# A change to a kernel

A Trainium2 kernel in raw Bass. Each change is traced through the code before it is run; then its result is given, and at the end why.

## The inputs

From the reference program:

~~~python
D_MODEL = 1024
BATCH = 1
SEQ = 1024
DEPTH = 1
GDN_HEADS = 4
GDN_HEAD_DIM = 128
GDN_WIDTH = GDN_HEADS * GDN_HEAD_DIM
CONV_WIDTH = 4
CHUNK = 64
SWA_HEADS = 8
SWA_HEAD_DIM = 64
SWA_WIDTH = SWA_HEADS * SWA_HEAD_DIM
DILATED_PATTERNS = ((128, 1), (512, 4), (2048, 16))
NUM_BUCKETS = 32
MAX_DISTANCE = 2048
MIX_WIDTH = GDN_WIDTH + SWA_WIDTH
IN_SIZES = (GDN_WIDTH, GDN_WIDTH, GDN_WIDTH, GDN_WIDTH, GDN_HEADS, GDN_HEADS,
            SWA_WIDTH, SWA_WIDTH, SWA_WIDTH)
IN_COLS = sum(IN_SIZES)
D_FF = ((-(-8 * D_MODEL // 3)) + 255) // 256 * 256
RMS_EPS = 1e-6
DEPTH_2 = 2
GRID_W = 64
CTX_LEN = 256
HEAD_DIM = 64
RWKV_HEADS = 6
GQA_Q_HEADS = 6
GQA_KV_HEADS = 2
GQA_REP = GQA_Q_HEADS // GQA_KV_HEADS
NA_HEADS = 4
RWKV_W = RWKV_HEADS * HEAD_DIM
GQA_W = GQA_Q_HEADS * HEAD_DIM
GQA_KV_W = GQA_KV_HEADS * HEAD_DIM
NA_W = NA_HEADS * HEAD_DIM
D_MIX = RWKV_W + GQA_W + NA_W
DECAY_RANK = 32
ICLR_RANK = 32
D_IN = sum(_SPLIT_SIZES)
Q_BLOCK = 128
NA_WIN_ROWS = 8
def setup_inputs(seed=0):
    out = dict(first_inputs(seed))
    for name, value in second_inputs(seed + 1).items():
        if name != "x":
            out[name + "_2"] = value
    return out
def setup_inputs(seed=0):
    import zlib
    import numpy as np
    out = dict(_drawn_inputs(seed))
    spreads = {}
    factors = {'ctx_2': 8.0,
     'c_ctx_2': 5.988,
     'b_mod_2': 8.0,
     'decay_w2_2': 8.0,
     'iclr_a0_2': 3.223,
     'iclr_a2_2': 2.901,
     'rwkv_k_k_2': 28.338,
     'rwkv_k_a_2': 8.0,
     'rwkv_gn_g_2': 8.0,
     'rwkv_gn_b_2': 64.0,
     'gqa_q_norm_2': 8.0,
     'gqa_k_norm_2': 8.0,
     'na_rpb_2': 64.0,
     'ln_b_2': 4.155}
    for name, (base, spread) in spreads.items():
        noise = np.random.default_rng([zlib.crc32(name.encode()), seed]).standard_normal(out[name].shape)
        drawn = base * np.exp(spread * noise) if base else spread * noise
        out[name] = __import__('jax').numpy.asarray(drawn.astype(out[name].dtype))
    for name, factor in factors.items():
        out[name] = (out[name] * factor).astype(out[name].dtype)
    return out
~~~

## The kernel

This version passes the check below. Parts that the changes do not touch are left out, as marked.

~~~python
import math
import numpy as np
import concourse.bass as bass
from concourse import mybir
from concourse.alu_op_type import AluOpType as ALU
F32 = mybir.dt.float32
F32R = mybir.dt.float32r
I32 = mybir.dt.int32
ACT = mybir.ActivationFunctionType
AX = mybir.AxisListType
BIG = 1.0e30
class Lane:
    LAG = {"s_pe": 90.0, "s_act": 140.0, "s_dve": 140.0, "s_pool": 90.0}
    WINDOW = 3413.0
    def __init__(self, nc, name, engine, step=1):
        self.name = name
        self.sem = nc.alloc_semaphore(name)
        self.e = engine
        self.step = step
        self.n = 0
        self.seen = {}
        self.clock = 0.0
        self.spent = 0.0
        self.when = [0.0]
        self.fence = None
        self.window, self.streamed, self.slow = 0, 0.0, 2.0
    def wait(self, *tokens):
        for t in tokens:
            if t is None:
                continue
            if isinstance(t, list):
                self.wait(*t)
                continue
            lane, value = t
            at = lane.when[value // lane.step]
            if at > self.clock:
                self.clock = at + (200.0 if self.name == "s_pe" else 0.0)
            if value > self.seen.get(lane.name, 0):
                self.seen[lane.name] = value
                self.e.wait_ge(lane.sem, value)
    def price(self, op, args, kw):
        name = op.__name__
        size = lambda a: math.prod(a.shape[1:])
        if self.name == "s_pe":
            return self.stream(name, args[0].dtype, args[1].dtype, size(args[0]), args[1].shape)
        n = max(size(a) for a in args if hasattr(a, "shape"))
        if self.name == "s_act":
            return 0.833 * n + (60.0 if name == "copy" else 185.0)
        if self.name == "s_dve":
            quick = name in ("tensor_copy", "tensor_scalar") and self.in_sbuf(args[0]) and self.in_sbuf(args[1])
            return (0.52 if quick else 1.042) * n + 75.0
        return (0.833 if name == "tensor_scalar" else 1.8) * n + 160.0 if args[-1] != ALU.pow else 164.0 * n + 300.0
# ... lines 53 to 66 left out
    def in_sbuf(self, ap):
        return ap.tensor.name != "P"
    def spend(self, op, args, kw):
        c = self.price(op, args, kw)
        self.clock += c
        self.spent += c
    def run(self, waits, op, *args, **kw):
        self.wait(*waits, self.fence)
        self.fence = None
        ins = op(*args, **kw)
        ins.then_inc(self.sem, self.step)
        self.n += self.step
        self.spend(op, args, kw)
        self.when.append(self.clock + self.LAG[self.name])
        return (self, self.n)
    def quiet(self, waits, op, *args, **kw):
        self.wait(*waits)
        op(*args, **kw)
        self.spend(op, args, kw)
    def last(self):
        return (self, self.n)
class Slot:
    step = 16
    def __init__(self, nc, name):
        self.name = name
        self.sem = nc.alloc_semaphore(name)
        self.n = 0
        self.when = [0.0]
    def start(self, lane, waits, out, in_):
        lane.wait(*waits)
        lane.e.dma_start(out, in_).then_inc(self.sem, 16)
        self.n += 16
        lane.clock += 50.0
        self.when.append(max(lane.clock, self.when[-1]) + 2200.0 + 4 * math.prod(out.shape) / 180.0)
        return (self, self.n)
    def last(self):
        return (self, self.n)
class Space:
    def __init__(self, base, size):
        self.at, self.end = (base + 7) // 8 * 8, base + size
    def take(self, n):
        a = self.at
        self.at += (n + 7) // 8 * 8
        assert self.at <= self.end, (self.at, self.end)
        return a
class Banks:
    def __init__(self, ids):
        self.ids = ids
        self.free = {b: [] for b in ids}
        self.at = 0
    def take(self):
        b = self.ids[self.at % len(self.ids)]
        self.at += 1
        return b, self.free[b]
    def release(self, b, *tokens):
        self.free[b] = list(tokens)
class Ring:
    def __init__(self, places):
        self.places = places
        self.free = [[] for _ in places]
        self.at = 0
    def take(self):
        i = self.at % len(self.places)
        self.at += 1
        return i, self.places[i], self.free[i]
    def release(self, i, *tokens):
        self.free[i] = list(tokens)
class Core:
    WORDS = 53104
    def __init__(self, nc):
        self.nc = nc
        self.PE = Lane(nc, "s_pe", nc.tensor)
# ... lines 139 to 143 left out
        self.M = nc.alloc_sbuf_tensor("M", [128, self.WORDS], F32)
        self.base = base
        self.rounded = []
        self.P = nc.alloc_psum_tensor("P", [128, 4096], F32)
        self.stores = []
        self.slots = {}
    def sb(self, at, n, p0=0, p1=128):
        return self.M[p0:p1, at:at + n]
    def round_here(self, *places):
        for at, n in places:
            t = self.nc.alloc_sbuf_tensor_at(f"R{len(self.rounded)}", [128, n], F32R, offset=self.base + 4 * at)
            self.rounded.append((at, n, t))
        return places[0][0]
    def sr(self, at, n):
        for a, size, t in reversed(self.rounded):
            if a <= at and at + n <= a + size:
                return t[:, at - a:at - a + n]
        raise ValueError((at, n))
    def sr3(self, at, a, b):
        return self.sr(at, a * b).rearrange("p (a b) -> p a b", b=b)
    def srf(self, at, n):
        return self.sr(at, n).bitcast(F32)
    def sb3(self, at, a, b, p0=0, p1=128, step=None):
        if step is None or step == b:
            return self.M[p0:p1, at:at + a * b].rearrange("p (a b) -> p a b", b=b)
        return self.M[p0:p1, at:at + a * step].rearrange("p (a b) -> p a b", b=step)[:, :, 0:b]
    def ps(self, bank, n=512, off=0, p0=0, p1=128):
        return self.P[p0:p1, bank * 512 + off:bank * 512 + off + n]
    def now(self):
        return [self.PE.last(), self.AC.last(), self.DV.last(), self.PO.last()]
    def slot(self, name):
        if name not in self.slots:
            self.slots[name] = Slot(self.nc, name)
        return self.slots[name]
    def store(self, slot, waits, out, in_):
        t = slot.start(self.SP, waits, out, in_)
        if slot not in self.stores:
            self.stores.append(slot)
        return t
    def finish(self):
        for s in self.stores:
            self.SP.wait(s.last())
class Weights:
    def __init__(self, k, name, units, raw, pair, unit_words, begin):
# ... lines 188 to 201 left out
    def views(self, i):
        _, kt, n = self.units[i]
        at = self.pair[i % len(self.pair)]
        return self.k.sr3(at, kt, n), self.k.sr3(at + self.words, kt, n)
    def fetch(self, upto):
        while self.dmas <= min(upto, len(self.units) - 1):
            i = self.dmas
            src, kt, n = self.units[i]
            r = i % len(self.raw)
            waits = self.begin if i < len(self.raw) else [self.split_at[i - len(self.raw)]]
            self.landed[i] = self.slots[r].start(self.k.SP, waits, self.k.sb3(self.raw[r], kt, n), src)
            self.dmas += 1
# ... lines 214 to 226 left out
    def get(self, i):
        self.split(i + len(self.pair) - 1)
        self.fetch(self.splits - 1 + len(self.raw))
        hi, lo = self.views(i)
        return hi, lo, self.split_at[i]
def product(k, out, lhs, rhs, kts, waits):
    PE = k.PE
    PE.wait(*waits)
    for i in range(kts):
        lh, ll = lhs(i)
        rh, rl = rhs(i)
        PE.quiet([], PE.e.matmul, out, lh, rh, start=(i == 0), stop=False)
        PE.quiet([], PE.e.matmul, out, lh, rl, start=False, stop=False)
        if i < kts - 1:
            PE.quiet([], PE.e.matmul, out, ll, rh, start=False, stop=False)
    return PE.run([], PE.e.matmul, out, ll, rh, start=False, stop=True)
C_ID, C_ONE, C_UT, C_PA, C_PB, C_ML = 0, 128, 256, 384, 512, 640
C_WORDS = C_ML + 14 * 128
def constants():
    i, j = np.arange(128)[:, None], np.arange(128)[None, :]
    parts = [i == j, i >= 0, i <= j, (j > i) * BIG, (j < i) * -BIG]
    for m in (1, 2, 4, 8, 16, 32, 64):
        low = (i // m % 2 == 1) & (j // m == i // m - 1)
        parts += [low, low.T]
    return np.concatenate([np.broadcast_to(p, (128, 128)).astype(np.float32) for p in parts], axis=1)
GH, GD, NT, NC = 4, 128, 1024, 8
V_CONV, V_ON, V_GPRE, V_GFFN, V_ALOG, V_DT = 0, 48, 49, 57, 65, 69
V1_WORDS = 73
def vec1(conv_w, onorm_g, g_mix_pre, g_ffn_pre, a_log, dt_bias):
    wide = lambda a: np.broadcast_to(a, (128, a.shape[-1]))
    return np.concatenate([
        conv_w[0].T.reshape(12, 128, 4).transpose(1, 0, 2).reshape(128, 48), onorm_g[0][:, None],
        g_mix_pre[0].reshape(8, 128).T, g_ffn_pre[0].reshape(8, 128).T, wide(a_log), wide(dt_bias)], axis=1)
# ... lines 260 to 273 left out
def load_norm_transpose(k, src_tiles, gains, hT, ntok, begin, xbuf, scratch, small, banks, name):
    AC, DV, PE, PO = k.AC, k.DV, k.PE, k.PO
    done = []
    n = len(src_tiles)
    for g in range(0, n, 4):
# ... lines 279 to 292 left out
        for kt in range(8):
            b, free = banks.take()
            PE.wait(t2, *free)
            for i in range(g, g + c):
                o = (PE.run if i == g + c - 1 else PE.quiet)(
# ... lines 298 to 307 left out
def block1_project(k, m, A, scr):
    AC, DV, PE, PO = k.AC, k.DV, k.PE, k.PO
# ... lines 310 to 312 left out
    def unit(kind, c0, n, what):
        units.append((w_in[:, c0:c0 + n].rearrange("(t p) n -> p t n", p=128), 8, n))
        kinds.append((kind, what))
# ... lines 316 to 324 left out
    W = Weights(k, "w1_", units, m.raw, m.pair, 2112, [])
# ... lines 326 to 340 left out
    for L in (PE, AC, DV, PO):
        L.wait(k.const_ready, k.vec_ready)
    k.round_here(*[(m.hT + i * NT, NT) for i in range(16)])
    hready = load_norm_transpose(k, tiles, m.vec + V_GPRE, m.hT, NT, [z], [m.qkv + 1024 * i for i in range(8)],
                                 m.u[0] + 3, m.small, banks, "h1")
    xdone = k.now()
    H = lambda kt, a, n: (k.sr(m.hT + kt * NT + a, n), k.sr(m.hT + (8 + kt) * NT + a, n))
    U = Ring(m.u)
    for i in range(2):
        U.release(i, xdone)
    ST = Ring(m.stage)
# ... lines 352 to 411 left out
def wide(ap, n):
    return ap.unsqueeze(2).broadcast_to([ap.shape[0], ap.shape[1], n])
def times(ap, n):
    return ap.unsqueeze(1).broadcast_to([ap.shape[0], n, ap.shape[1]])
class GdnSmall:
    def __init__(self, s):
        self.a = {n: s.take(32) for n in ("x", "nx", "e", "u", "d", "iu", "ln", "g", "beta", "G", "eG",
                                          "rk", "rq", "ssk", "ssq", "sV", "sA", "sX", "so", "sK", "egc", "oss")}
        self.ea = s.take(4)
def gdn_smalls(k, m, sm, bank):
    AC, DV, PE, PO = k.AC, k.DV, k.PE, k.PO
# ... lines 423 to 449 left out
def gdn_prepare(k, m, sm, ready, h, F, banks, out):
    AC, DV, PE, PO = k.AC, k.DV, k.PE, k.PO
# ... lines 452 to 526 left out
def side(ap, m, second):
    if len(ap.shape) == 2:
        return ap.rearrange("p (b x) -> p b x", x=2 * m)[:, :, second * m:second * m + m]
    return ap.rearrange("p i (b x) -> p i b x", x=2 * m)[:, :, :, second * m:second * m + m]
def inverse(k, A, T, R, Z, n, m0, m1, ready, banks, F, want, step=128):
    AC, DV, PE, PO = k.AC, k.DV, k.PE, k.PO
# ... lines 533 to 574 left out
def inverse_start(k, A, T, R, Z, n, ready, banks, step=128):
    AC, DV, PE, PO = k.AC, k.DV, k.PE, k.PO
# ... lines 577 to 588 left out
def gdn_chain(k, m, sm, heads, Fs, ready, banks, X, done):
    AC, DV, PE, PO = k.AC, k.DV, k.PE, k.PO
    col = lambda n, h, c: k.sb(sm.a[n] + 4 * c + h, 1)
    S = [X["S0"], X["S1"]]
# ... lines 593 to 596 left out
    for c in range(8):
# ... lines 598 to 616 left out
            t = PE.run([tv, free["S"]], PE.e.matmul, k.ps(bS, 128, 128 * i), k.sb(Fs[i]["K"] + 128 * c, 128), k.sb(X["v"] + 128 * i, 128), start=True, stop=True)
# ... lines 618 to 625 left out
        for i, h in enumerate(heads):
            o = k.ps(bO, 128, 128 * i)
            if c:
                PE.quiet([free["O"]], PE.e.matmul, o, k.sb(m.qkv + h * NT + 128 * c, 128), k.sb(s0 + 128 * i, 128), start=True, stop=False)
            t = PE.run([free["O"]], PE.e.matmul, o, k.sb(Fs[i]["Mq"] + 128 * c, 128), k.sb(X["v"] + 128 * i, 128), start=(c == 0), stop=True)
        for i, h in enumerate(heads):
# ... lines 632 to 641 left out
def gdn_output(k, m, sm, h, F, ready, banks):
    AC, DV, PE, PO = k.AC, k.DV, k.PE, k.PO
# ... lines 644 to 662 left out
def gdn(k, m, sm, space, begin, banks_prep):
# ... lines 664 to 668 left out
    X = {"S0": space.take(256), "S1": space.take(256), "x": space.take(256), "v": space.take(256), "sq": space.take(128), "begin": begin}
    for hp in range(2):
        Fs, out = [], {}
        for i in range(2):
            F = dict(keep[i], **tmp)
# ... lines 674 to 676 left out
            yield from gdn_prepare(k, m, sm, ready, 2 * hp + i, F, banks_prep, out)
            begin = begin + F["inv"] + [k.now()]
            Fs.append(F)
        done = []
        X["begin"] = begin
        yield from gdn_chain(k, m, sm, [2 * hp, 2 * hp + 1], Fs, out, banks_prep.ids[0:3], X, done)
        for b in banks_prep.ids:
            banks_prep.release(b, k.now())
        for i in range(2):
            yield from gdn_output(k, m, sm, 2 * hp + i, Fs[i], done, banks_prep)
        begin = [k.now()]
def distance_tables(rel_bias):
    d = np.arange(128)[:, None] + 896 - np.arange(1024)[None, :]
    count = (d >= 0) * ((d <= 128).astype(int) + ((d % 4 == 0) & (d <= 512)) + (d % 16 == 0))
    far = np.maximum(d, 1).astype(np.float32)
    log_b = 16 + (np.log(far / 16) / math.log(2048 / 16) * 16).astype(np.int32)
    bucket = np.where(d < 16, np.maximum(d, 0), np.minimum(log_b, 31))
    mask = np.where(count > 0, np.log(np.maximum(count, 1)), -BIG).astype(np.float32)
    return bucket, mask
def dilated(k, m, A, scr, space, begin, mix, banks_s, banks_t, bank_o, name):
    AC, DV, PE, PO, SP = k.AC, k.DV, k.PE, k.PO, k.SP
# ... lines 698 to 700 left out
    S = Ring([space.take(1024) for _ in range(2)])
    PT = Ring([space.take(1024) for _ in range(2)])
    st = space.take(64)
    O = Ring([space.take(128) for _ in range(2)])
# ... lines 705 to 711 left out
    def load(hp):
        tb = []
        for h in range(2):
            t = slots[f"b{h}"].start(SP, [bias_free[h]], k.sb(bias[h], 1024), A["dbias"][2 * hp + h])
            tb.append(PO.run([t, tmask], PO.e.tensor_tensor, k.sb(bias[h], 1024), k.sb(bias[h], 1024), k.sb(mask, 1024), ALU.add))
        tq = slots["q"].start(SP, [qk_free, k.spilled], k.sb(qk, 1024), scr["qb"][hp])
        tk = slots["k"].start(SP, [], k.sb(qk + 1024, 1024), scr["kb"][hp])
        tv = slots["v"].start(SP, [v_free], k.sb3(V, 8, 128), scr["vb"][:, :, 128 * hp:128 * hp + 128])
        got.update(b=tb, q=tq, k=tk, v=tv)
    P = {}
# ... lines 722 to 742 left out
        P[n] = dict(r=r, at=at, p=t, w=w, ss=ss, v=got["v"])
# ... lines 744 to 777 left out
    def outputs(n):
        hp, i, h = items[n]
        x = P[n]
        t = PE.run([x["o"], bfree[0]], PE.e.transpose, k.ps(bank_o, 128, 256), k.sb(x["oat"], 128), k.ident)
        O.release(x["or"], t)
        hi, lo = mix[hp]
        a = AC.run([t, begin], AC.e.copy, k.sr(hi + 128 * i, 128), k.ps(bank_o, 128, 256))
        d = DV.run([a], DV.e.tensor_tensor, k.sr(lo + 128 * i, 128), k.ps(bank_o, 128, 256), k.srf(hi + 128 * i, 128), ALU.subtract)
        bfree[0] = [d]
        k.mix_ready[4 + hp] = d
    N = len(items)
# ... lines 789 to 802 left out
NEVER = 1.0e12
class On:
    def __init__(self, lane, *tokens):
        self.lane, self.tokens = lane, list(tokens)
def ready_at(tokens):
    if isinstance(tokens, list):
        return max([ready_at(t) for t in tokens] + [0.0])
    if isinstance(tokens, float):
        return tokens
    return tokens[0].when[tokens[1] // tokens[0].step] if tokens else 0.0
# ... lines 813 to 819 left out
        before = [(l.spent, l.n) for l in lanes]
# ... lines 821 to 834 left out
def weave(k, *streams):
    for _ in woven(k, *streams):
        pass
def rms_rows(k, src, tok, st, scratch, n=1):
    AC, DV, PO = k.AC, k.DV, k.PO
    t = AC.run([tok, AC.last()], AC.e.activation, k.sb(scratch, 1024), k.sb(src, 1024), ACT.Square, accum_out=k.sb(st, 1))
    t = DV.run([t], DV.e.tensor_scalar, k.sb(st + 1, 1), k.sb(st, 1), 1.0 / 1024, 1e-6, ALU.mult, ALU.add)
    return PO.run([t], PO.e.tensor_tensor, k.sb(st + 2, 1), k.sb(st + 1, 1), k.neghalf, ALU.pow)
def out1(k, m, A, scr, mixA, begin, banks):
    AC, DV, PE, PO, SP = k.AC, k.DV, k.PE, k.PO, k.SP
# ... lines 845 to 847 left out
    Y = Ring([s.take(1024) for _ in range(2)])
# ... lines 849 to 851 left out
    W = Weights(k, "wo_", [(A["w_out"][i].rearrange("p (t n) -> p t n", n=256), 8, 256) for i in range(4)], m.raw2, pair, 2048, begin)
# ... lines 853 to 879 left out
GROUPS = [(0, 5), (5, 10), (10, 14), (14, 18), (18, 22)]
def ffn(k, m, A, scr, begin, banks):
    AC, DV, PE, PO, SP = k.AC, k.DV, k.PE, k.PO, k.SP
# ... lines 883 to 899 left out
    W = Weights(k, "wf_", units, raw, pair, 2048, [begin])
    tiles = [lambda i=i: k.x1_ready[i] for i in range(8)]
    hT = {"hi": hi_at, "lo": lo_at}
    z = k.now()
    hready = norm_transpose_pair(k, m, x1, tiles, m.vec + V_GFFN, hi_at, lo_at, fT, [begin], banks)
    H = lambda kt, a, n: (k.sr(hi_at + kt * NT + a, n), k.sr(lo_at + kt * NT + a, n))
    T = Ring(tmp)
# ... lines 907 to 910 left out
    for i in range(len(kinds)):
# ... lines 912 to 948 left out
        yield
    m.ffn_done = k.now()
    gp, scratch = pair[0], pair[0] + 1024
    tg = k.slot("fg").start(SP, [k.now()], k.sb(gp, 1024), A["g_ffn_post"].broadcast_to([128, 1024]))
    xs = [k.slot(f"fx{i}") for i in range(8)]
    for tt in range(8):
# ... lines 955 to 963 left out
def norm_transpose_pair(k, m, x_at, tiles, gains, hi_at, lo_at, scratch, begin, banks):
    AC, DV, PE, PO = k.AC, k.DV, k.PE, k.PO
# ... lines 966 to 981 left out
def pack(w, cols):
    kk, n = w.shape
    return np.ascontiguousarray(w.reshape(kk // 128, 128, n // cols, cols).transpose(2, 1, 0, 3)).reshape(n // cols, 128, -1)
def pack_gu(a, b):
    k, n = a.shape
    w = np.stack([a.reshape(k // 128, 128, n // 128, 128), b.reshape(k // 128, 128, n // 128, 128)], axis=3)
    return np.ascontiguousarray(w.transpose(2, 1, 0, 3, 4)).reshape(n // 128, 128, -1)
def block1(k, A, scr):
    m = Map()
    k.ident = k.sb(C_ID, 128)
    k.neghalf = k.sb(m.small + 48, 1)
    weave(k, (block1_project(k, m, A, scr), 1))
    begin = [k.now(), k.spilled]
    sm = GdnSmall(Space(m.small + 152, 748))
    space = Space(m.free, Core.WORDS - m.free)
    mixA = [(space.take(1024), space.take(1024)) for _ in range(4)]
    k.round_here(*[(a, 1024) for p in mixA for a in p])
    weave(k, (gdn(k, m, sm, space, begin, Banks([5, 6, 7])), 1.0),
          (dilated(k, m, A, scr, space, begin, mixA, [0, 1], Banks([2, 3]), 4, "d"), 1.0))
    banks = Banks([0, 1, 2, 3, 4, 5, 6, 7])
    begin = [k.now()]
    for b in banks.ids:
        banks.release(b, begin)
    weave(k, (out1(k, m, A, scr, mixA, begin, banks), 1))
    begin = [k.now(), [s.last() for s in m.x1s]]
    weave(k, (ffn(k, m, A, scr, begin, banks), 1))
    return m
AA = math.exp(-0.5)
C2_BD, C2_MF, C2_MB, C2_B16, C2_B4, C2_RS = 0, 128, 384, 640, 768, 832
C2_WORDS = 832 + 1304
def constants2():
    i, j = np.arange(128)[:, None], np.arange(128)[None, :]
    t = (np.arange(128) % 64)[:, None]
    s = np.arange(64)[None, :]
    f = np.concatenate([-1.0 * (s < t), 1.0 * (t < s), 1.0 * (t <= s), 1.0 * (t <= s)], axis=1)
    b = np.concatenate([-1.0 * (s < t), 1.0 * (t > s), 1.0 * (t >= s), 1.0 * (t >= s)], axis=1)
    rs = np.broadcast_to((np.arange(1304) % 65 != 0)[None, :], (128, 1304))
    return np.concatenate([i // 64 == j // 64, f, b, i // 16 == j // 16, t // 16 == s // 16, rs], axis=1).astype(np.float32)
V2_CONV, V2_W0, V2_A0, V2_KK, V2_KA, V2_RK, V2_GG, V2_GB = 0, 30, 36, 42, 45, 48, 51, 54
V2_WORDS = 57
def lora(w2, a2):
    z = np.zeros((3, 128, 4, 128), np.float32)
    for i, w in enumerate((w2[0], w2[1], a2[0], a2[1])):
        z[:, 32 * i:32 * i + 32, i, :] = w.reshape(32, 3, 128).transpose(1, 0, 2)
    return z.reshape(3, 128, 512)
def vec2(conv, w0, a0, kk, ka, rk, gg, gb):
    col = lambda a: a.reshape(-1, 128).T
    return np.concatenate([conv.T.reshape(10, 128, 3).transpose(1, 0, 2).reshape(128, 30), col(w0), col(a0), col(kk), col(ka), col(rk), col(gg), col(gb)], axis=1)
SEGS = ((0, 0, 256), (258, 256, 1024))
PARTS = ((0, 512), (512, 512), (1024, 256))
# ... lines 1032 to 1042 left out
        self.S = [t(128), t(128)]
# ... lines 1044 to 1046 left out
        self.P, self.N, self.ic, self.acc = t(1304), t(1304), t(1280), t(1280)
# ... lines 1048 to 1059 left out
def conv3(k, mem, src, tile, dst, waits, free):
    SP, DV = k.SP, k.DV
# ... lines 1062 to 1074 left out
def ones_bd(k, tmp, t, banks, post):
    PE = k.PE
    out = []
    for at, n in PARTS:
        b, free = banks.take()
        t2 = PE.run([t, free], PE.e.matmul, k.ps(b, n), k.bd, k.sb(tmp + at, n), start=True, stop=True)
        r = post(b, at, n, t2)
        banks.release(b, r)
        out.append(r)
    return out
def pads(k, mem, free):
    PO = k.PO
    mem.raw_free = [[PO.run([free, PO.last()], PO.e.memset, k.sb(mem.raw + a, n), 0.0) for a, n in ((0, 1), (257, 2), (1283, 1))]]
def rwkv_start(k, mem, A, src, begin):
    AC, DV, PO, SP = k.AC, k.DV, k.PO, k.SP
# ... lines 1090 to 1102 left out
def half_sigma(k, t, ap):
    return k.PO.run([t], k.PO.e.tensor_scalar, ap, ap, 0.5, 0.5, ALU.mult, ALU.add)
def rwkv_whole(k, mem, src, p, free, banks):
    AC, DV, PE, PO = k.AC, k.DV, k.PE, k.PO
# ... lines 1107 to 1223 left out
def rwkv_grams(k, mem, p, banks, scr):
    AC, DV, PE, PO, SP = k.AC, k.DV, k.PE, k.PO, k.SP
# ... lines 1226 to 1260 left out
    N, X, XT = g4(n0), g4(x0), g4(xt0)
# ... lines 1262 to 1278 left out
def rwkv_group(k, mem, p, s, kp, free, banks):
    AC, DV, PE, PO = k.AC, k.DV, k.PE, k.PO
# ... lines 1281 to 1295 left out
    for d in range(2):
        o = 64 * c0[d]
        b, bf = banks.take()
        PE.wait(bf, tc[d])
        for e in range(2):
            q = 128 * (2 * d + e)
# ... lines 1302 to 1316 left out
    G = []
# ... lines 1318 to 1330 left out
    F = {}
# ... lines 1332 to 1335 left out
def rwkv_chain(k, mem, s, kp, banks):
    AC, DV, PE, PO = k.AC, k.DV, k.PE, k.PO
    bA, bB = banks
    ch = mem.ch
    for n in (2 * s, 2 * s + 1):
# ... lines 1341 to 1344 left out
        G = lambda d, j: k.sb(kp["G"] + 384 * q[d] + 128 * j, 128)
        K = lambda a, d: k.sb(kp[a] + 128 * q[d], 128)
        half = lambda a, d: k.sb(a + 64 * d, 64)
        D = lambda d: k.sb(mem.D[d] + c[d], 1)
        V = lambda d: k.sb(mem.vt + 64 * c[d] - 64 * d, 128)
        full = lambda a, d: k.ps(a[0], 128, a[1] + 128 * d)
        own = lambda a, d: k.ps(a[0], 64, a[1] + 192 * d)
        X, S, U, Y = (bB, 0), (bB, 256), (bA, 0), (bA, 256)
        PE.wait(kp["ready"], mem.whole, ch["B"])
        for d in range(2):
            t = (PE.run if start and d else PE.quiet)([], PE.e.matmul, full(X, d), G(d, 0), V(d), start=True, stop=start)
            if not start:
                t = (PE.run if d else PE.quiet)([ch["S"]], PE.e.matmul, full(X, d), K("kkh", d), k.sb(s0, 128), start=False, stop=True)
        for d in range(2):
            tx = AC.run([t, ch["x"]], AC.e.copy, half(mem.X, d), own(X, d))
# ... lines 1360 to 1363 left out
        yield [tx]
        PE.wait(tx, ch["A"])
        for d in range(2):
            t = (PE.run if d else PE.quiet)([], PE.e.matmul, full(U, d), K("R" if d == 0 else "T", d), k.sb(mem.X, 128), start=True, stop=True)
# ... lines 1368 to 1370 left out
        yield [tu]
        PE.wait(tx, tu)
        for d in range(2):
            PE.quiet([], PE.e.matmul, full(S, d), K("kht", d), V(d), start=True, stop=False)
            t = (PE.run if d else PE.quiet)([], PE.e.matmul, full(S, d), K("bht", d), k.sb(mem.U, 128), start=False, stop=True)
        ts = []
        for d in range(2):
# ... lines 1378 to 1383 left out
        for d in range(2):
            if not start:
                PE.quiet([], PE.e.matmul, full(Y, d), K("rh", d), k.sb(s0, 128), start=True, stop=False)
            PE.quiet([], PE.e.matmul, full(Y, d), G(d, 1), V(d), start=start, stop=False)
            t = (PE.run if d else PE.quiet)([], PE.e.matmul, full(Y, d), G(d, 2), k.sb(mem.U, 128), start=False, stop=True)
        ch["u"] = [t]
        ch["s"] = [t]
# ... lines 1391 to 1402 left out
def rwkv_post(k, mem, src, p, scr_mix, banks, need_ctx):
    AC, DV, PE, PO, SP = k.AC, k.DV, k.PE, k.PO, k.SP
    c0 = 0 if need_ctx else 4
    C = 20 - c0
    W = 64 * C
# ... lines 1408 to 1438 left out
def rwkv(k, mem, A, src, scr, begin, banks, banks2, need_ctx):
    AC, DV, PE, PO = k.AC, k.DV, k.PE, k.PO
# ... lines 1441 to 1469 left out
T_AV, T_AG, T_NV, T_NG = 0, 128, 512, 768
T_WORDS = 1024
COLS = [0, 256, 512, 768, 1024, 1280, 2688, 2944]
TOKS = [1664, 1920, 2176, 2432, 3200, 3456]
def pack_cols(w):
    one = lambda c, n: np.ascontiguousarray(w[:, c:c + n].reshape(8, 128, n).transpose(1, 0, 2)).reshape(128, -1)
    full = np.stack([one(c, 256) for c in COLS + TOKS])
    return full, one(1536, 128)
def rope_tables():
    t = np.arange(1024)
    row, col = (t // 64).astype(np.float32), (t % 64).astype(np.float32)
    inv = (np.float32(10000.0) ** (-np.arange(16, dtype=np.float32) / np.float32(16))).astype(np.float32)
    ar, ac = row[:, None] * inv, col[:, None] * inv
    ang = np.concatenate([ar, ar, ac, ac], axis=1)
    sign = np.where(np.arange(64) // 16 % 2 == 0, -1.0, 1.0)
    f = lambda a: a.reshape(8, 128, 64).transpose(1, 0, 2).reshape(128, 512)
    return np.concatenate([f(np.cos(ang)), f(np.sin(ang) * sign)], axis=1).astype(np.float32)
# ... lines 1487 to 1499 left out
def modulation(k, mod, A, raw, slots, cvec, bank, begin, wait_c):
    PE, DV, SP = k.PE, k.DV, k.SP
# ... lines 1502 to 1517 left out
def make_h(k, mod, x_at, ready, hT, tok0, tiles, seq, tmp, begin, banks):
    AC, DV, PE, PO = k.AC, k.DV, k.PE, k.PO
    col = lambda i: k.sb(mod + 2 * i + seq, 1)
    T = Ring([tmp, tmp + 512])
# ... lines 1522 to 1526 left out
    for g in range(0, tiles, 4):
        n = min(4, tiles - g)
        W = 128 * n
# ... lines 1530 to 1543 left out
def project(k, A, scr, hT, space, hready, begin, banks, layer, tag):
    AC, DV, PE, PO, SP = k.AC, k.DV, k.PE, k.PO, k.SP
# ... lines 1546 to 1563 left out
    W = Weights(k, tag, units, raw, pair, 2048, begin)
    H = lambda kt, a, n: (k.sr(hT + kt * 1280 + a, n), k.sr(hT + 10240 + kt * 1280 + a, n))
# ... lines 1566 to 1625 left out
def norm_rope(k, A, scr, space, begin, banks, layer, tag):
    AC, DV, PE, PO, SP = k.AC, k.DV, k.PE, k.PO, k.SP
    rope, gains = space.take(1024), space.take(128)
    gc, gs = space.take(1024), space.take(1024)
    X = Ring([space.take(512) for _ in range(2)])
    Y = Ring([space.take(512) for _ in range(2)])
    Z = Ring([space.take(512) for _ in range(2)])
# ... lines 1633 to 1650 left out
    for tt in (2, 3, 4, 5, 6, 7, 8, 9, 0, 1):
# ... lines 1652 to 1670 left out
        for j, (a, b_) in zip(([0] if h0 == 0 else []) + [1], parts):
# ... lines 1672 to 1675 left out
            C = times(k.sb(gc + 512 * j + 64 * (tt - 2), 64), n)
            t1 = DV.run([t, yf, tt_], DV.e.tensor_tensor, k.sb3(y, 8, 64)[:, a:b_, :], k.sb3(src, 8, 64)[:, a:b_, :], C, ALU.mult)
            q4 = lambda at, v: k.sb3(at, 8, 64)[:, a:b_, :].rearrange("p h (c s x) -> p h c s x", s=2, x=16)[:, :, :, v, :]
            for v in range(2):
                S = k.sb(gs + 512 * j + 64 * (tt - 2), 64).rearrange("p (c s x) -> p c s x", s=2, x=16)[:, :, v, :].unsqueeze(1).broadcast_to([128, n, 2, 16])
# ... lines 1681 to 1700 left out
    def __init__(self, k, space, tag):
        t = space.take
        self.q, self.k1, self.k2 = t(1280), t(1280), t(1280)
        self.v, self.gate = t(1280), t(1280)
        self.E, self.Mid, self.pen = t(1024), t(896), t(704)
        self.S = Ring([t(1280) for _ in range(3)])
        self.PT = Ring([t(1280) for _ in range(2)])
        self.mix = Ring([t(128) for _ in range(2)])
        self.st = t(64)
        k.round_here(*[(a, 1280) for a in (self.q, self.k1, self.k2)])
        self.slots = {n: k.slot(tag + n) for n in ("q", "k0", "k1", "v", "g", "e", "p", "o0", "o1")}
def attention(k, A, scr, am, begin, banks, bank_o, layer):
    AC, DV, PE, PO, SP = k.AC, k.DV, k.PE, k.PO, k.SP
# ... lines 1714 to 1764 left out
            te = sl["e"].start(SP, [free], k.sb(am.E, 1024), A["win_bias"][2 * (t - 3) + half])
            te = PO.run([te, tpen, got["zero"], PO.last()], PO.e.tensor_tensor, k.sb3(am.E, 16, 64), k.sb3(am.E, 16, 64), times(k.sb(am.pen, 64), 16), ALU.add)
            w.append(PO.run([te, free], PO.e.tensor_tensor, k.sb(am.Mid, 640), k.sb(am.E + 192, 640), k.sb(am.pen + 64, 640), ALU.add))
        else:
            w.append(got["zero"])
        got["head"] = w
    def load_tile(t):
        free = [begin, got["through"]]
        v, c = (T_AV, T_AG + 128 * t) if t < 3 else (T_NV + 128 * (t - 3), T_NG + 128 * (t - 3))
        w = [sl["g"].start(SP, [free], k.sb3(am.gate + lo, 10 - lo // 128, 128), scr["tok"][:, lo // 128:10, c:c + 128])]
        if t == 0 or t >= 3:
            w.append(sl["v"].start(SP, [free], k.sb3(am.v, 10, 128), scr["tok"][:, :, v:v + 128]))
            got["v"] = w[1]
        got["tile"] = [w[0], got["v"]]
    ofree = [begin]
    w8 = lambda n, i: k.sb(am.st + 8 * (n % 8) + i, 1)
    def scores(n):
        x = items[n]
        x["r"], at, free = am.S.take()
        x["at"] = at
        c = 0
        for i, (segs, bias) in enumerate(x["chunks"]):
            b, bf = banks.take()
            o, w = 0, sum(s[1] for s in segs)
            for ks, cw in segs:
                PE.quiet([got["head"], bf], PE.e.matmul, k.ps(b, cw, o), k.sr(am.q + 128 * x["tb"], 128), k.sr(am.k1 + ks, cw), start=True, stop=False)
                t = PE.run([], PE.e.matmul, k.ps(b, cw, o), k.sr(am.q + 128 * x["tb"], 128), k.sr(am.k2 + ks, cw), start=False, stop=True)
                o += cw
            m = DV.run([t, free, DV.last()], DV.e.tensor_tensor_reduce, k.sb(at + c, w), k.ps(b, w), k.sb(bias, w), scale=-1.0,
                       scalar=w8(n, i - 1) if i else BIG * 8, op0=ALU.add, op1=ALU.min, accum_out=w8(n, i))
            banks.release(b, m)
            c += w
            if i < len(x["chunks"]) - 1:
                yield
        got["scored"] = [t, m]
        x["w"] = c
        x["p"] = AC.run([m], AC.e.activation, k.sb(at, c), k.sb(at, c), ACT.Exp, bias=w8(n, len(x["chunks"]) - 1), scale=-1.0, accum_out=w8(n, 4))
    def turn(n):
        x = items[n]
        x["ptr"], at, free = am.PT.take()
        x["pt"], x["pts"] = at, []
        for i, c in enumerate(range(0, x["w"], 512)):
            cw = min(512, x["w"] - c)
            b, bf = banks.take()
            for j in range(0, cw, 128):
                t = (PE.run if j + 128 >= cw else PE.quiet)([x["p"], bf], PE.e.transpose, k.ps(b, 128, j), k.sb(x["at"] + c + j, 128), k.ident)
            if (n + i) % 3 == 2:
                x["pts"].append(DV.run([t, free], DV.e.tensor_copy, k.sb(at + c, cw), k.ps(b, cw)))
            else:
                x["pts"].append(AC.run([t, free], AC.e.copy, k.sb(at + c, cw), k.ps(b, cw)))
            banks.release(b, x["pts"][-1])
            if c + 512 < x["w"]:
                yield
        am.S.release(x["r"], t)
    def values(n):
        x = items[n]
        N = len(x["vals"])
        for j, kt in enumerate(x["vals"]):
            t = (PE.run if j == N - 1 else PE.quiet)([x["pts"], got["tile"], ofree[0]], PE.e.matmul, k.ps(bank_o, 128), k.sb(x["pt"] + 128 * j, 128), k.sb(am.v + 128 * kt, 128),
                                                    start=(j == 0), stop=(j == N - 1))
        am.PT.release(x["ptr"], t)
        d = DV.run([x["p"]], DV.e.reciprocal, w8(n, 5), w8(n, 4))
        o = k.sb(am.gate + 128 * x["tb"] + 64 * x["half"], 64)
        x["o"] = DV.run([d, t, got["tile"]], DV.e.scalar_tensor_tensor, o, k.ps(bank_o, 64, 64 * x["half_v"]), w8(n, 5), o, ALU.mult, ALU.mult)
        ofree[0] = [x["o"]]
        got["through"] = [t, x["o"]]
    def output(n):
        x = items[n]
        if not x["half"]:
            return
        t = PE.run([x["o"], ofree[0]], PE.e.transpose, k.ps(bank_o, 128, 256), k.sb(am.gate + 128 * x["tb"], 128), k.ident)
        r, at, free = am.mix.take()
        a = AC.run([t, free], AC.e.copy, k.sb(at, 128), k.ps(bank_o, 128, 256))
        ofree[0] = [a]
        got["through"] = [t]
        am.mix.release(r, k.store(sl[f"o{r}"], [a], scr["mix"][3 + x["t"]][:, 128 * x["tb"]:128 * x["tb"] + 128], k.sb(at, 128)))
    N = len(items)
    done = {turn: 0, values: 0, output: 0}
    def upto(stage, n):
        while done[stage] < min(n, N):
            r = stage(done[stage])
            if r is not None:
                yield from r
            done[stage] += 1
    for n in range(N + 3):
        if n < N and items[n]["load"]:
            if items[n]["half"] == 0 and n:
                yield from upto(turn, n)
                yield [items[n - 1]["pts"]]
                yield from upto(values, n)
                yield [items[n - 1]["o"]]
                yield from upto(output, n)
            load_head(items[n]["t"], items[n]["half"])
            if items[n]["half"] == 0:
                load_tile(items[n]["t"])
            yield [got["head"]]
        if n < N:
            yield from scores(n)
        yield [items[n - 1]["p"]] if 0 < n <= N else None
        yield from upto(turn, n)
        yield [items[n - 2]["pts"]] if n >= 2 and n - 2 < N else None
        yield from upto(values, n - 1)
        if n >= 3:
            yield [items[n - 3]["o"]]
            yield from upto(output, n - 2)
    am.done = [sl["o0"].last(), sl["o1"].last()]
def out2(k, A, scr, mod, space, begin, banks, layer, x_at, ctx_at, final, tag):
    AC, DV, PE, PO, SP = k.AC, k.DV, k.PE, k.PO, k.SP
    pair = [space.take(4096) for _ in range(4)]
    raw = [space.take(2048) for _ in range(2)]
    mx = [space.take(1024) for _ in range(2)]
    mp = [space.take(2048) for _ in range(2)]
    k.round_here(*[(a + 1024 * i, 1024) for a in mp for i in range(2)])
    gate = [space.take(1024) for _ in range(2 if layer == 0 else 1)]
    lng, lnb = space.take(1024), space.take(1024)
    Y = Ring([space.take(1024) for _ in range(2)])
    st = space.take(200)
    for i in range(2):
        Y.release(i, begin)
    W = Weights(k, tag + "w", [(A["w_out"][i].rearrange("p (t n) -> p t n", n=256), 8, 256) for i in range(4)], raw, pair, 2048, begin)
    W.split(3)
    sl = {n: k.slot(tag + n) for n in ("g", "b", "m0", "m1", "o0", "o1")}
    xs = [k.slot(f"{tag}x{i}") for i in range(10)]
    tg = sl["g"].start(SP, [begin], k.sb(lng, 1024), A["ln_g"].broadcast_to([128, 1024]))
    tb = sl["b"].start(SP, [begin], k.sb(lnb, 1024), A["ln_b"].broadcast_to([128, 1024]))
    tgate = []
    for s in range(len(gate)):
        t = DV.run([begin, k.mod_ready], DV.e.tensor_tensor, k.sb3(Y.places[0], 8, 128), times(k.ident, 8), wide(k.sb3(mod, 24, 2)[:, 16:24, s], 128), ALU.mult)
        for half in range(2):
            b, free = banks.take()
            t2 = PE.run([t, free], PE.e.matmul, k.ps(b), k.ones, k.sb(Y.places[0] + 512 * half, 512), start=True, stop=True)
            a = AC.run([t2, begin], AC.e.copy, k.sb(gate[s] + 512 * half, 512), k.ps(b))
            banks.release(b, a)
        tgate.append(a)
        begin = [begin, t2]
    Y.release(0, t2)
    k.x_ready, k.ctx_ready = [], []
    order = list(range(2, 10)) + ([0, 1] if layer == 0 else [])
    mready = {}
    mfree = [begin, begin]
    mraw = [begin, begin]
    def fetch(n):
        tt, r = order[n], n % 2
        t = sl[f"m{r}"].start(SP, [mraw[r], k.mix_done], k.sb3(mx[r], 8, 128), scr["mix"][:, :, 128 * tt:128 * tt + 128].rearrange("t p n -> p t n"))
        a = AC.run([t, mfree[r]], AC.e.copy, k.sr(mp[r], 1024), k.sb(mx[r], 1024))
        d = DV.run([a, mfree[r]], DV.e.tensor_tensor, k.sr(mp[r] + 1024, 1024), k.sb(mx[r], 1024), k.srf(mp[r], 1024), ALU.subtract)
        mraw[r] = [d]
        mready[n] = d
    for tt in order:
        xa = k.sb(x_at + 1024 * (tt - 2), 1024) if tt >= 2 else k.sb(ctx_at + 1024 * tt, 1024)
        xs[tt].start(SP, [begin], xa, (scr["x"][tt - 2] if tt >= 2 else A["ctx"][tt]))
    fetch(0)
    for n, tt in enumerate(order):
        if n + 1 < len(order):
            fetch(n + 1)
        r = n % 2
        s = 0 if tt >= 2 else 1
        xa = k.sb(x_at + 1024 * (tt - 2), 1024) if tt >= 2 else k.sb(ctx_at + 1024 * tt, 1024)
        q, yat, yfree = Y.take()
        y = k.sb(yat, 1024)
        for u in range(4):
            hi, lo = W.views(u)
            b, bfree = banks.take()
            t = product(k, k.ps(b, 256), lambda kt: (k.sr(mp[r] + 128 * kt, 128), k.sr(mp[r] + 1024 + 128 * kt, 128)),
                        lambda kt: (hi[:, kt, :], lo[:, kt, :]), 8, [W.split_at[u], bfree, mready[n]])
            t = DV.run([t, yfree, tgate[s]], DV.e.tensor_tensor, k.sb(yat + 256 * u, 256), k.ps(b, 256), k.sb(gate[s] + 256 * u, 256), ALU.mult)
            banks.release(b, t)
        mfree[r] = [PE.last()]
        t = DV.run([t, xs[tt].last()], DV.e.scalar_tensor_tensor, y, xa, ALPHA, y, ALU.mult, ALU.add)
        s0 = st + 20 * n
        t1 = DV.run([t], DV.e.bn_stats, k.sb(s0, 6), k.sb(yat, 512))
        t2 = DV.run([t], DV.e.bn_stats, k.sb(s0 + 6, 6), k.sb(yat + 512, 512))
        t = DV.run([t1, t2], DV.e.bn_aggr, k.sb(s0 + 12, 2), k.sb3(s0, 2, 6))
        t = DV.run([t], DV.e.tensor_scalar, k.sb(s0 + 14, 1), k.sb(s0 + 13, 1), 1e-5, None, ALU.add)
        t = PO.run([t], PO.e.tensor_tensor, k.sb(s0 + 15, 1), k.sb(s0 + 14, 1), k.neghalf, ALU.pow)
        t = DV.run([t], DV.e.tensor_scalar, y, y, k.sb(s0 + 12, 1), k.sb(s0 + 15, 1), ALU.subtract, ALU.mult)
        t = DV.run([t, tg], DV.e.tensor_tensor, y, y, k.sb(lng, 1024), ALU.mult)
        t = PO.run([t, tb], PO.e.tensor_tensor, xa, y, k.sb(lnb, 1024), ALU.add)
        Y.release(q, t)
        (k.x_ready if tt >= 2 else k.ctx_ready).append(t)
        if final is not None:
            k.store(sl[f"o{r}"], [t, sl[f"o{r}"].last()], final[128 * (tt - 2):128 * (tt - 2) + 128, :], xa)
        elif tt >= 2:
            k.store(sl[f"o{r}"], [t, sl[f"o{r}"].last()], scr["x"][tt - 2], xa)
        yield
ALPHA = 4 ** 0.25
def run_all(it):
    for _ in it:
        pass
def scratch(nc):
    dram = lambda n, s: nc.dram_tensor("scr_" + n, s, F32).ap()
    return {n: dram(n, s) for n, s in {
        "vb": (128, 8, 512), "qb": (4, 128, 1024), "kb": (4, 128, 1024), "x1": (8, 128, 1024), "x": (8, 128, 1024), "col": (13, 128, 1280),
        "tok": (128, 10, T_WORDS), "qk": (8, 2, 128, 1280), "a16": (320, 256), "t16": (2, 320, 256), "mix": (8, 128, 1280)}.items()}
def build(nc, names, args, out):
    k = Core(nc)
    A = dict(zip(names, args))
    scr = scratch(nc)
    k.ones = k.sb(C_ONE, 128)
    m = block1(k, A, scr)
    block2(k, m, A, scr, out)
    k.finish()
def block2(k, m, A, scr, out):
    AC, DV, PE, PO, SP = k.AC, k.DV, k.PE, k.PO, k.SP
    base = m.small + 64
    s = Space(base, Core.WORDS - base)
    k.c2 = s.take(C2_WORDS)
    k.bd = k.sb(k.c2, 128)
    mods = [s.take(72) for _ in range(2)]
    cvec = s.take(16)
    low = s.at
    x2 = k.x2_at
    begin = [k.now()]
    xst = k.slot("x2s")
    assert low <= x2
    for i in range(8):
        t = k.store(xst, [k.x2[i], xst.last()], scr["x"][i], k.sb(x2 + 1024 * i, 1024))
    tc = k.slot("c2").start(SP, [begin], k.sb(k.c2, C2_WORDS), A["const2"])
    tv = k.slot("cv").start(SP, [begin], k.sb(cvec, 16), A["cvec"])
    tv = AC.run([tv], AC.e.activation, k.sb(cvec, 16), k.sb(cvec, 16), ACT.Silu)
    for L in (PE, AC, DV, PO):
        L.wait(tc)
    banks = Banks(list(range(8)))
    for b in banks.ids:
        banks.release(b, begin)
    mslots = [k.slot(f"mw{i}") for i in range(3)]
    k.h_ready = []
    hT = Core.WORDS - 20480
    top = Space(x2 + 8192, hT - x2 - 8192)
    mraw = [top.take(2048) for _ in range(2)]
    ctx_at = top.take(2048)
    tmp = top.take(1024)
    xt = k.slot("cx")
    tx = xt.start(SP, [begin], k.sb3(ctx_at, 2, 1024), A["ctx"].rearrange("t p n -> p t n"))
    B0 = {n: A[n + "0"] for n in ("w_mod", "b_mod")}
    run_all(modulation(k, mods[0], B0, mraw, mslots, cvec, 7, begin, tv))
    banks.release(7, k.mod_ready)
    run_all(make_h(k, mods[0], x2, [k.x2], hT, 256, 8, 0, tmp, begin, banks))
    run_all(make_h(k, mods[0], ctx_at, [tx], hT, 0, 2, 1, tmp, k.now(), banks))
    for layer in range(2):
        L = {n: A[n + str(layer)] for n in ("w_mod", "b_mod", "w_cols", "w_rg", "w_out", "vec2", "lora", "rope", "qk_gain", "win_bias", "win_pen", "ln_g", "ln_b") if n + str(layer) in A}
        for n in ("rope", "win_pen"):
            L[n] = A[n]
        L["ctx"] = A["ctx"]
        begin = [k.now(), [(xst, xst.n)]]
        for b in banks.ids:
            banks.release(b, begin)
        k.qk = None
        space = Space(low, hT - low)
        b6 = Banks([0, 1, 2, 3, 4, 5])
        b2 = Banks([6, 7])
        for bb in (b6, b2):
            for b in bb.ids:
                bb.release(b, begin)
        weave(k, (project(k, L, scr, hT, space, k.h_ready, begin, b6, layer, "p_"), 1),
              (norm_rope(k, L, scr, space, begin, b2, layer, "n_"), 1))
        begin = [k.now(), k.spilled, k.qk_spilled]
        space = Space(low, Core.WORDS - low)
        br, ba = Banks([0, 1]), Banks([4, 5, 6])
        for bb in (br, ba):
            for b in bb.ids:
                bb.release(b, begin)
        am = AttnMem(k, space, "a_")
        mem = RwkvMem(k, space, "r_")
        weave(k, (rwkv(k, mem, L, scr["col"], scr, begin, br, [2, 3], layer == 0), 1.0),
              (attention(k, L, scr, am, begin, ba, 7, layer), 1.0))
        begin = [k.now(), mem.done, am.done]
        k.mix_done = [mem.done, am.done]
        space = Space(low + 10240, Core.WORDS - low - 10240)
        x_at, ctx_at = low, low + 8192
        for b in banks.ids:
            banks.release(b, begin)
        run_all(out2(k, L, scr, mods[layer], space, begin, banks, layer, x_at, ctx_at, out if layer else None, "o_"))
        if layer == 0:
            begin = [k.now()]
            top = Space(x_at + 10240, hT - x_at - 10240)
            mraw = [top.take(2048) for _ in range(2)]
            tmp = top.take(1024)
            k.h_ready = []
            B1 = {n: A[n + "1"] for n in ("w_mod", "b_mod")}
            for b in banks.ids:
                banks.release(b, begin)
            run_all(modulation(k, mods[1], B1, mraw, mslots, cvec, 7, begin, tv))
            banks.release(7, k.mod_ready)
            run_all(make_h(k, mods[1], x_at, [k.x_ready], hT, 256, 8, 0, tmp, begin, banks))
            run_all(make_h(k, mods[1], ctx_at, [k.ctx_ready], hT, 0, 2, 1, tmp, k.now(), banks))
def lay_out(i):
    c = np.ascontiguousarray
    bucket, dmask = distance_tables(None)
    dr, dc, pen = window_tables()
    a = {
        "x": i["x"], "w_in": i["w_in"], "const": constants(),
        "vec1": vec1(i["conv_w"], i["onorm_g"], i["g_mix_pre"], i["g_ffn_pre"], i["a_log"], i["dt_bias"]),
        "dbias": i["rel_bias"][bucket].transpose(2, 0, 1), "dmask": dmask, "w_out": pack(i["w_out"][0], 256),
        "w_gu": pack_gu(i["w_gate"][0], i["w_up"][0]), "w_down": pack(i["w_down"][0], 256),
        "g_mix_post": i["g_mix_post"], "g_ffn_post": i["g_ffn_post"],
        "const2": constants2(), "rope": rope_tables(), "win_pen": pen, "ctx": i["ctx_2"][0].reshape(2, 128, 1024),
        "cvec": np.stack([i["c_2"][0].reshape(8, 128).T, i["c_ctx_2"].reshape(8, 128).T], axis=2).reshape(128, 16),
    }
    for l in range(2):
        p = lambda n: i[n + "_2"][l]
        full, rg = pack_cols(p("w_in"))
        a.update({
            f"w_mod{l}": pack(p("w_mod"), 256), f"b_mod{l}": p("b_mod").reshape(24, 128).T, f"w_cols{l}": full, f"w_rg{l}": rg, f"w_out{l}": pack(p("w_out"), 256),
            f"vec2{l}": vec2(p("rwkv_conv"), p("decay_w0"), p("iclr_a0"), p("rwkv_k_k"), p("rwkv_k_a"), p("rwkv_r_k").reshape(-1), p("rwkv_gn_g"), p("rwkv_gn_b")),
            f"lora{l}": lora(p("decay_w2"), p("iclr_a2")),
            f"qk_gain{l}": np.broadcast_to(np.concatenate([p("gqa_q_norm"), p("gqa_k_norm")])[None, :], (128, 128)),
            f"win_bias{l}": p("na_rpb")[:, dr, dc], f"ln_g{l}": p("ln_g")[None, :], f"ln_b{l}": p("ln_b")[None, :],
        })
    return {n: c(v) for n, v in a.items()}
def kernel(**inputs):
    import numpy as _np
    import concourse.bacc as _bacc
    from concourse import mybir as _mybir
    from concourse.bass_utils import run_bass_kernel_spmd as _run
    laid = lay_out({n: _np.asarray(v) for n, v in inputs.items()})
    nc = _bacc.Bacc("TRN2", target_bir_lowering=False, num_devices=1)
    arrays, args = {}, []
    for name, a in laid.items():
        arrays[f"in_{name}_dram"] = a
        args.append(nc.dram_tensor(f"in_{name}_dram", a.shape, _mybir.dt.from_np(a.dtype), kind="ExternalInput").ap())
    out = nc.dram_tensor("out_0_dram", (1024, 1024), _mybir.dt.float32, kind="ExternalOutput").ap()
    build(nc, list(laid), args, out)
    r = _run(nc, [arrays], core_ids=[0])
    return r.results[0]["out_0_dram"].reshape(1, 1024, 1024)
~~~

## The check

Each version is built for the chip and then run in the instruction-level simulator with its race detector on. The run must end, and the outputs must be finite and agree with the reference within bounds. A version can fail by a data race, a semaphore race, a deadlock, NaN or inf, wrong values, a read of memory that it has not written, or a refusal by the build. The simulator fills memory that was never written with NaN and refuses most reads of bytes that still belong to an earlier tile.

## Change 1, to the kernel above

~~~diff
--- before.py
+++ after.py
@@ -1962,6 +1962,10 @@
     scr = scratch(nc)
     k.ones = k.sb(C_ONE, 128)
     m = block1(k, A, scr)
+    k.PE.e.matmul(k.P[64:128, 0:64], k.M[0:128, 0:64], k.M[0:128, 64:128], start=True, stop=True)
+    k.PE.e.matmul(k.P[64:128, 0:64], k.M[64:128, 0:64], k.M[64:128, 64:128], start=True, stop=True)
+    k.PE.e.matmul(k.P[64:128, 0:64], k.M[0:64, 0:64], k.M[0:64, 64:128], start=True, stop=True)
+    k.PE.e.matmul(k.P[0:64, 0:64], k.M[64:128, 0:64], k.M[64:128, 64:128], start=True, stop=True)
     block2(k, m, A, scr, out)
     k.finish()
 def block2(k, m, A, scr, out):
~~~

### Trace

1. The diff has one hunk, in `build`, between `block1` and `block2`: four bare `matmul` calls on the tensor engine.
   - Call 1: out `P[64:128, 0:64]`, operands `M[0:128, 0:64]` and `M[0:128, 64:128]`.
   - Call 2: same out, operands on partitions 64:128.
   - Call 3: same out, operands on partitions 0:64.
   - Call 4: out `P[0:64, 0:64]`, operands on partitions 64:128.
   - All have `start=True, stop=True`. All outputs lie in bank 0 (`bank * 512` = 0). No `Lane` method, wait or increment is involved.

2. Are the operands legal? Calls contract 128, 64, 64 and 64 rows; each lhsT has 64 columns and each output 64 partitions. N = 64 fp32 is 256 bytes, inside one 2 KiB bank. Start partitions are 0 or 64, and both operands of each call share one. `M` is SBUF fp32 and `P` is PSUM fp32. Nothing here gives the build a reason to refuse.

3. Are the bytes read initialised? `C_ID` is 0 and `C_ONE` is 128, so words 0 to 127 are the identity. `block1_project` runs `L.wait(k.const_ready, k.vec_ready)` for PE. Block 2 places its memory from `m.small + 64` and `low` upwards, while `k.ident` keeps naming words 0 to 127. The values are finite and still present.

4. Do later counts change? The calls bypass `run`, so `self.n` and `s_pe` are unchanged. `k.now()` in `block2` still names the last counted PE instruction of block 1. Later tokens have the same values, so there is no hang and no semaphore ambiguity from these calls.

5. Do leftover values reach an output? Bank 7 goes to the first `modulation`; bank 0 is first handed out later by `Banks.take()`, inside `make_h`, whose body is left out. Printed PE users open their own groups, for example `start=(i == 0)` in `product`. PE matmuls complete in program order, so a later opening write on PE overwrites this data. No value fault is visible.

6. What orders call 1 after the last reader of bank 0? Before it, `ffn` ran with all eight banks. A bank's reader is normally awaited when that bank is taken again, through the `free` list. The final use of bank 0 is not taken again within `ffn`. After the unit loop, `m.ffn_done = k.now()` only stores tokens, and `tg` makes SP wait on `k.now()`, not PE. The release of banks with `begin` comes inside `block2`, after the four calls. No printed PE wait covers the final evacuation of bank 0. The use of bank 0 near the end and any weight wait that might cover it lie in lines left out, so this race is likely but not proved.

7. Do the four calls conflict with each other? Call 2 uses array rows 64 to 127 and writes bank 0, partitions 64 to 127. Call 3 uses array rows 0 to 63 and writes the same bank, partitions and columns. Nothing stands between them. The Trainium skill's PSUM page says that different row tiles may not access one bank at the same time, that software must synchronise them, and that two such writes into one bank and quadrant raise `PSUM_COLLISION`, with error 1004 seen at four or more fp32 columns. Here there are 64 columns.

8. Does in-order execution on PE save calls 2 and 3? The TensorE page states that matmuls start and complete in program order, but that tiles in distinct row groups run concurrently, about 4 ns apart. Order of completion therefore does not keep the two writes apart. The conflict stands on printed lines alone. Call 4 returns to rows 64 to 127 after call 3 and writes partitions 0 to 63 of bank 0. Those are other quadrants, but AWS's rule for row tiles names the whole bank, so that pair is suspect as well. Call 1 spans all four row groups and overlaps with call 2's rows, so that pair is less exposed.

9. Does the existing kernel mix row tiles like this? The printed `rwkv_chain` gives its matmuls whole 128-row operands even for 64-wide heads (`V(d)` and `full` are 128 wide). In the printed code, half-row contraction comes in with calls 2 to 4, so these accesses are of a new kind there.

10. Weighing: legality, initialisation, counts and values close. Two findings remain, and both are unordered accesses to bank 0. The possible one is call 1 against a late `ffn` reader, and it would be met first. The one resting on printed lines is call 2 against call 3, two row tiles writing one bank and quadrant with no wait. Either would be reported as a race or bank conflict before any wrong output. The forecast is a data race; the residual doubt is whether the simulator's detector models row tiles and whether hidden `ffn` waits cover bank 0.

Verdict before the run: it fails with a data race (chance of passing: 10 in 100).

### Result

The version failed with a data race.

~~~text
PsumBankConflict: PSUM bank conflict (core 0): PE WRITE(P) and the earlier DVE READ(P) both use PSUM bank 0, partitions 64-95, and nothing orders them: the earlier instruction is DVE instruction #1011 and engine PE is only synchronized with DVE instructions through #1010.
Prior Instruction I-13261 : DVE TensorTensor wait:S[s_dve]>=892 out=[dt.float32@M_set+12376:[[53104, 128], [1, 256]]] in=[dt.float32@P_set:[[4096, 128], [1, 256]], dt.float32@M_set+12376:[[53104, 128], [1, 256]]] op=AluOpType.add  update:S[s_dve]++1
Current Instruction I-13479 :  PE Matmult out=[dt.float32@P_set+262144:[[4096, 64], [1, 64]]] in=[dt.float32@M_set+64:[[53104, 128], [1, 64]], dt.float32@M_set:[[53104, 128], [1, 64]]] start_tensor_calc=True stop_tensor_calc=True tile_size=(128, 64) tile_position=(0, 64) 
~~~

## Trying a fix

Step 6 found this: call 1, I-13479, writes bank 0, partitions 64-95, while DVE instruction #1011, I-13261, reads it; PE is synchronized only through #1010. Call 1 needs a wait on `k.now()`. For steps 7 and 8 the try puts a completion wait between row tiles, hence counted calls.

~~~diff
--- before.py
+++ after.py
@@ -1963,8 +1963,8 @@
     k.ones = k.sb(C_ONE, 128)
     m = block1(k, A, scr)
-    k.PE.e.matmul(k.P[64:128, 0:64], k.M[0:128, 0:64], k.M[0:128, 64:128], start=True, stop=True)
-    k.PE.e.matmul(k.P[64:128, 0:64], k.M[64:128, 0:64], k.M[64:128, 64:128], start=True, stop=True)
-    k.PE.e.matmul(k.P[64:128, 0:64], k.M[0:64, 0:64], k.M[0:64, 64:128], start=True, stop=True)
-    k.PE.e.matmul(k.P[0:64, 0:64], k.M[64:128, 0:64], k.M[64:128, 64:128], start=True, stop=True)
+    t = k.PE.run([k.now()], k.PE.e.matmul, k.P[64:128, 0:64], k.M[0:128, 0:64], k.M[0:128, 64:128], start=True, stop=True)
+    t = k.PE.run([t], k.PE.e.matmul, k.P[64:128, 0:64], k.M[64:128, 0:64], k.M[64:128, 64:128], start=True, stop=True)
+    t = k.PE.run([t], k.PE.e.matmul, k.P[64:128, 0:64], k.M[0:64, 0:64], k.M[0:64, 64:128], start=True, stop=True)
+    k.PE.run([t], k.PE.e.matmul, k.P[0:64, 0:64], k.M[64:128, 0:64], k.M[64:128, 64:128], start=True, stop=True)
     block2(k, m, A, scr, out)
     k.finish()
~~~

The wait on `k.now()` covers DVE #1011 and every other counted access of block 1. Each later call waits for the one before, and `begin` in `block2` then counts call 4 before bank 0 is reused. `s_pe` rises by four, with `self.n` in step. The risks are the left-out `stream` method, which prices these shapes, and the moved PE clock, which may alter what `weave` interleaves. Both look small. Chance of passing: 91 in 100.

The patched version passed the check.

The run confirms that the patched version passes the check; it was not run on a chip. The wait on `k.now()` cures the fault at call 1. It orders more than the message needs, since it also waits for the last counted instructions of ScalarE and Pool. The try says that call 1 needs a wait on `k.now()`; for the reported pair a wait that covers DVE #1011 is enough. All four calls keep their operands and outputs. The waits between the calls were not tested alone, so the run does not prove that the check needs them.

## Why change 1 failed

The deciding rule, from the message and the Trainium skill's PSUM page, is that two engines on one bank and quadrant must be ordered. In the kernel before the change, all uses of bank 0 in block 1 were followed by `begin = [k.now()]` and `banks.release(b, begin)` in `block2`, which hand the next taker the tokens to await; the bare calls stood ahead of that. The lines in block 1 that use bank 0 are left out, so the reader, DVE #1011, is known from the message alone.

A chip is exposed too. That page says an overlap raises `PSUM_COLLISION` and mostly gives the reader wrong data. Whether the two accesses overlap in time was not run.

The trace in hindsight. The forecast was right. Step 6 decided it, although it rested partly on `ffn` lines left out and called the race only likely; the message settles it. Step 10 rightly expected this pair to be met first.

Steps 7 and 8 named a second fault, calls 2 and 3 on different row tiles in bank 0. The failing run stopped at call 1, so this was not run. The patched version makes each call wait for the one before, so it does not have it. Whether the detector models row tiles stays open.

To carry over. When bare matmuls are added outside a kernel's bank allocator, check that PE is ordered after the last ScalarE or VectorE access, read or write, to each bank and quadrant they write. Stored tokens do not count, and another engine's wait counts only if PE waits for something that follows it. For operands of fewer than 128 rows, also check that different row tiles of one tiling mode do not write one bank and quadrant without ordering.
